# A change to a kernel

A Trainium2 kernel in raw Bass. Each change is traced through the code before it is run; then its result is given, and at the end why.

## The inputs

From the reference program:

~~~python
D_MODEL = 1024
BATCH = 1
SEQ = 256
DEPTH = 2
N_MEM = 256
EPS = 1e-6
NEG_INF = -1e30
Q_BLOCK = 128
DIFF_HEADS = 8
DIFF_QK_DIM = 64
DIFF_V_DIM = 2 * DIFF_QK_DIM
DIFF_QK_WIDTH = 2 * DIFF_HEADS * DIFF_QK_DIM
DIFF_WIDTH = DIFF_HEADS * DIFF_V_DIM
DIL_GROUPS = ((128, 1), (512, 4), (2048, 16))
N_DIL_GROUPS = len(DIL_GROUPS)
DIL_HEADS = 4
DIL_HEAD_DIM = 128
DIL_WIDTH = DIL_HEADS * DIL_HEAD_DIM
DIL_QKV_WIDTH = N_DIL_GROUPS * DIL_WIDTH
MEM_HEADS = 4
MEM_HEAD_DIM = 128
MEM_WIDTH = MEM_HEADS * MEM_HEAD_DIM
N_BRANCH = 3
REL_BUCKETS = 32
REL_MAX_DIST = 1024
N_BIAS_HEADS = DIFF_HEADS + N_DIL_GROUPS * DIL_HEADS
IN_SIZES = (DIFF_QK_WIDTH, DIFF_QK_WIDTH, DIFF_WIDTH, DIFF_WIDTH,
            DIL_QKV_WIDTH, DIL_QKV_WIDTH, DIL_QKV_WIDTH, DIL_WIDTH,
            MEM_WIDTH, MEM_WIDTH, N_BRANCH * D_MODEL)
N_IN = sum(IN_SIZES)
DEPTH_2 = 4
N_MIXERS = 3
HEAD_DIM = 64
RMS_EPS = 1e-6
SWA_Q_HEADS = D_MODEL // HEAD_DIM
SWA_KV_HEADS = SWA_Q_HEADS // 4
def setup_inputs(seed=0):
    out = dict(first_inputs(seed))
    for name, value in second_inputs(seed + 1).items():
        if name != "x":
            out[name + "_2"] = value
    return out
def setup_inputs(seed=0):
    import zlib
    import numpy as np
    out = dict(_drawn_inputs(seed))
    spreads = {}
    factors = {'g_norm': 3.313,
     'g_mem': 8.0,
     'swa_sinks_2': 8.0,
     'gla_b_gate_2': 5.036,
     'gla_head_norm_2': 5.271}
    for name, (base, spread) in spreads.items():
        noise = np.random.default_rng([zlib.crc32(name.encode()), seed]).standard_normal(out[name].shape)
        drawn = base * np.exp(spread * noise) if base else spread * noise
        out[name] = __import__('jax').numpy.asarray(drawn.astype(out[name].dtype))
    for name, factor in factors.items():
        out[name] = (out[name] * factor).astype(out[name].dtype)
    return out
~~~

## The kernel

This version passes the check below. Parts that the changes do not touch are left out, as marked.

~~~python
import math
from contextlib import ExitStack
import numpy as np
import concourse.bass as bass
from concourse import mybir
F32 = mybir.dt.float32
F32R = mybir.dt.float32r
ALU = mybir.AluOpType
ACT = mybir.ActivationFunctionType
AXX = mybir.AxisListType.X
P = 128
D = 1024
# ... lines 13 to 24 left out
COL = dict(gain=0, c=64, head=72)
# ... lines 26 to 101 left out
class Engine:
    def __init__(self, e):
        self.e, self.met = e, {}
    def wait_ge(self, sem, value):
        if self.e is not None and self.met.get(id(sem), 0) < value:
# ... lines 107 to 114 left out
    def activation(self, out, a, func, bias=0.0, scale=1.0, accum=None):
        return self.e.activation(out, a, func, bias=bias, scale=scale, accum_out=accum) if self.e else self
# ... lines 117 to 120 left out
    def tensor_scalar(self, out, a, s1, s2, op0, op1=None):
# ... lines 122 to 136 left out
        self.ps, self.S, self.W = ps, S, W
# ... lines 138 to 141 left out
        self.ps, self.S, self.W = s.ps[:, k, :], s.S[:, 520 * k:520 * k + 514], s.W[:, 768 * k:768 * k + 512]
# ... lines 143 to 146 left out
        self.tok = [[[], []] for _ in range(8)]
        self.tok_hi = [[[], []] for _ in range(8)]
        self.free = [[] for _ in range(8)]
# ... lines 150 to 173 left out
        self.kind, self.n, self.name, self.s, self.kw = kind, n, name, 0, kw
# ... lines 175 to 177 left out
        self.kw[k] = v
    def ev(self, engine, what):
        return engine + "_att", (self.name, what)
class Memory:
    def __init__(self, nc, ctx, I, C, out):
        def sb(name, shape, dt=F32):
            return ctx.enter_context(nc.sbuf_tensor(name, shape, dt))
        self.I, self.C, self.out = I, C, out
# ... lines 186 to 207 left out
        self.S = [sb(f"S{j}", [P, 1040]) for j in range(2)]
        self.W = [sb(f"W{j}", [P, 1536]) for j in range(2)]
        self.GB = [ctx.enter_context(nc.psum_tensor(f"G{i}", [P, 512], F32)) for i in range(4)]
# ... lines 211 to 214 left out
    res, at = [], 0
# ... lines 216 to 247 left out
    for hf in range(2):
# ... lines 249 to 264 left out
def layer2_pieces(I, l):
# ... lines 266 to 268 left out
    kind, j = l % 3, l // 3
# ... lines 270 to 320 left out
class Order:
    def __init__(self, M, tally, eng):
        self.M, self.e, self.at, self.up = M, Engine(eng), tally.at, tally.up
        self.HT, self.OT = TA(M.HTh, M.HTl), TA(M.OTh, M.OTl)
# ... lines 325 to 327 left out
        self.gfree, self.gheld, self.gnext = [[] for _ in range(4)], [False] * 4, 0
        self.pfree, self.pbusy = [[] for _ in range(NB)], [False] * NB
        self.smn, self.nid = 0, 0
        self.pend, self.live, self.place, self.age = [], [None] * 2, list(self.slots), 0
        self.stream = weight_stream(M.I)
        self.piece, self.half, self.halves, self.adaq, self.held, self.steps = 0, 0, [], [], 0, 0
        self.raw_free = [[] for _ in range(NRAW)]
# ... lines 335 to 341 stand in the diff
        self.seat, self.clk, self.loose = None, {"PE": 0, "DVE": 0, "ACT": 0}, []
        self.afree, self.aheld, self.bclk = [[] for _ in range(4)], [False] * 4, [0] * 8
# ... lines 344 to 351 left out
    def new(self, sem):
# ... lines 353 to 358 stand in the diff
        self.gnext += 1
        return g
# ... lines 361 to 366 left out
    def blk(self, n):
        return Blk(self, n)
    def mk_blk(self, n):
        def fits():
            return any(not any(self.pbusy[k:k + n]) for k in range(NB - n + 1)) and (
                self.pbusy.count(False) >= n + 2 or not self.busy())
        if self.seats and self.busy() and not fits():
            self.advance(lambda: fits() or not self.busy())
        return Blk(self, n)
    def busy(self):
        return bool(self.pend) or bool(self.loose) or any(x is not None for x in self.live)
    def spend(self, engine, us, ready=0):
        self.clk[engine] = max(self.clk[engine], ready) + us
        return self.clk[engine]
    def bank_ps(self, b):
        return self.M.GB[b][:, :] if b < 4 else self.M.AB[b // 2 - 2][:, b % 2, :]
    def bank_free(self, b):
        return self.gfree[b] if b < 4 else self.afree[b - 4]
# ... lines 385 to 390 left out
        self.bclk[b] = at
# ... lines 392 to 395 left out
    def room(self, what):
        if what in ("lg", "d", "s"):
            free = [(max(self.bclk[b], self.bclk[b + 1]), b) for b in self.pairs if not (self.aheld[b - 4] or self.aheld[b - 3])]
        else:
            free = [(self.bclk[b], b) for b in range(4) if not self.gheld[b]]
            free = free if len(free) > self.spare else []
            free = free + [(self.bclk[b], b) for b in range(4, 8)
                           if not self.aheld[b - 4] and (self.late() or b // 2 * 2 not in self.pairs)]
        return min(free) if free else (0, None)
# ... lines 405 to 421 stand in the diff
                        continue
                    at = max(at, soonest)
                can.append((at, u["age"], engine, us, bank, u))
# ... lines 425 to 427 left out
            at, _, engine, us, bank, u = min(can, key=lambda x: x[:2])
# ... lines 429 to 439 left out
    def queue(self, kind, name, ops, begin, **kw):
        self.age += 1
        kw.setdefault("there", lambda: True)
        return Unit(kind, len(ops), name, ops=ops, ends=[begin], age=self.age, b={}, **kw)
    def heads(self, name, t, bias=False, **kw):
        w = t + 1
        ops = [("PE", "lg", 0, (1.2 if bias else 0.75) * w, 0), ("DVE", "max", 0, 0.35 + 0.72 * w, 1),
# ... lines 447 to 451 left out
    def four(self, u, what, kc, b):
        sl, end = u["sl"], u["ends"][-1]
        if what in ("lg", "tr", "pv"):
# ... lines 455 to 468 left out
        elif what == "norm":
            self.hand_back(u["b"]["pv", 0], [u.ev("ve", "norm")], end)
            sl.S_free, sl.W_free = [u.ev("pe", f"tr{u['t']}")], [u.ev("pe", "pv")]
            st, out = u["st"], u["out"]
# ... lines 473 to 475 left out
            if out["n"] == 2:
                ops = [("PE", "tr", 0, 0.5, 0), ("ACT", "hi", 0, 0.62, 1), ("DVE", "lo", 0, 0.7, 2)]
# ... lines 478 to 507 left out
    def fetch(self):
        i = self.piece
        self.piece += 1
        kind, key, segs = self.stream[i]
# ... lines 512 to 557 left out
    def ada_sums(self, age=6):
        while self.adaq and self.steps - self.adaq[0][4] >= age and not all(self.gheld):
            l, u, b, acc, _ = self.adaq.pop(0)
# ... lines 561 to 573 left out
        self.gfree[g] = [have]
# ... lines 575 to 581 left out
        b, src = self.mk_blk(4), self.M.mrows[l, c:c + 8, :].rearrange("c p -> (c p)")
        b.tok = [self.load("POOL", f"mr{l}_{c}", b.a, src.unsqueeze(0).to_broadcast([P, D]), b.w + [self.mod_ev[l]])]
        return b
    def modulated(self, l, jn):
        return Norm(self, self.mod_row(l, 48 + 8 * jn), self.mod_row(l, 24 * jn))
    def gemm(self, A, b0, key, K, modes, evac):
        if self.seats:
            self.advance(lambda: self.gheld.count(False) > 2)
        gs = [self.gbank(), self.gbank()]
        nk = K // P
        for g in gs:
            self.gheld[g] = True
        for kk in range(0, nk, 2):
            end = kk == nk - 2
            n, lo = self.take(key)
            used, first = ("pe_w", n), ("pe_first", n)
            self.h_mm(A, b0 + kk, n % NSPL, lo, modes, gs, kk == 0, end, [self.gfree[g] for g in gs], used, first)
# ... lines 599 to 605 stand in the diff
                if end:
# ... lines 607 to 621 stand in the diff
        return f
    def ev_silu(self, blk):
        def f(g, ps, full):
            return self.silu2(blk, g, ps, full)
# ... lines 626 to 631 stand in the diff
    def load(self, queue, name, dst, src, waits=()):
        ev = (name, "in")
        self.h_load(queue, ev, dst, src, waits)
        return ev
    def mean(self, t, N):
        q, done = self.smc(1), self.new("ve_n")
# ... lines 638 to 641 left out
        done = self.new("po_r")
# ... lines 643 to 645 left out
        done = self.new("ac_sq")
# ... lines 647 to 652 left out
        c, done = slice(u * 512, u * 512 + 512), self.new("ve_n")
        self.h_xa(N.row[t].a[:, c], src, N.A.a[:, c], ready, N.A.tok + N.row[t].w, done)
        N.row[t].tok = N.row[t].tok + [done]
    def row_gain(self, name, src, queue="POOL"):
        b = self.mk_blk(4)
        b.tok = [self.load(queue, name, b.a, src.unsqueeze(0).to_broadcast([P, D]), b.w)]
# ... lines 659 to 661 left out
        mean, done = self.new("ve_n"), self.new("po_r")
# ... lines 663 to 668 left out
    def affine(self, t, c, g, tr, scol, bcol, ctok, hn=False):
        tmp, have = self.mk_blk(2), self.new("ac_tr" if c else "ve_tr")
        self.h_affine(g, tmp, c, hn, scol, bcol, tr, ctok, have)
        self.gfree[g] = [have]
        return tmp, have
    def split_tr(self, t, c, g, dst, tmp, have, const=1.0):
        hi, lo = self.new("ac_tr"), self.new("ve_tr")
        src = (self.M.GB[g][:, :] if tmp is None else tmp.a).rearrange("p (k q) -> p k q", k=4)
        self.h_split_tr(dst.hi[:, 4 * c:4 * c + 4, t * P:t * P + P], dst.lo[:, 4 * c:4 * c + 4, t * P:t * P + P],
                        src, const if tmp is None else None, have, dst.waits(4 * c, 4), hi, lo)
# ... lines 679 to 683 left out
    def to_T(self, src, ready, dst, scol=None, bcol=None, const=1.0, ctok=(), nk=8, hn=False):
# ... lines 685 to 747 left out
    def setup(self):
        M, I, C = self.M, self.M.I, self.M.C
# ... lines 750 to 760 left out
        for r0, r1, src in rows:
# ... lines 762 to 783 left out
        N = Norm(self, None)
# ... lines 785 to 791 left out
        self.gfree[g], self.gfree[g2] = [self.tcols], [self.tadb]
# ... lines 793 to 802 left out
        self.gfree[g] = [self.tbt]
        for b in (ohb, rbb):
            b.release([self.tbt, mm, self.tnlam])
    def write_scratch(self, after):
        self.scr.append(self.load("POOL", "scr", self.M.scratch,
                                  self.btb.a[0:20, :].unsqueeze(1).to_broadcast([20, P, 512]), [self.tbt, after]))
# ... lines 809 to 819 stand in the diff
            self.hold(b)
            if what == "lg":
                self.hold(b + 1)
    def let_go(self, u, what, kc, free):
        b = u["b"][what, kc]
        for k in (b, b + 1) if what == "lg" else (b,):
            self.hand_back(k, free, u["ends"][-1])
# ... lines 827 to 841 stand in the diff
            self.let_go(u, "pv", 0, [u.ev("ac", "sq"), u.ev("ve", "oc")])
        elif what == "y":
# ... lines 844 to 857 stand in the diff
        if what == "max":
            u["nm"], u["su"], u["nm2"], u["rc"] = (self.smc(2) for _ in range(4))
# ... lines 860 to 866 stand in the diff
        elif what == "o":
            self.let_go(u, "pv", 0, [u.ev("ve", "o")])
        elif what == "lo":
            self.OT.write(h, 1, [u.ev("ve", "lo")])
            u["tmp"].release([u.ev("ve", "lo")])
# ... lines 872 to 878 stand in the diff
        self.grasp(u, what, kc, b)
        if what == "max":
            u["nm"], u["su"], u["rc"] = self.smc(1), self.smc(1), self.smc(1)
# ... lines 882 to 892 stand in the diff
            self.let_go(u, "pv", 0, [u.ev("ve", "o")])
        elif what == "lo":
            self.OT.write(4 + h, 1, [u.ev("ve", "lo")])
            u["tmp"].release([u.ev("ve", "lo")])
# ... lines 897 to 903 stand in the diff
        if what in ("d", "s"):
# ... lines 905 to 917 left out
        if what in ("e", "m"):
# ... lines 919 to 927 left out
    def fin(self, u, what, kc, b):
# ... lines 929 to 939 left out
        elif what == "y":
# ... lines 941 to 943 left out
            if len(out["ready"]) == 2:
                ops = [("PE", "tr", 0, 0.5, 0), ("ACT", "hi", 0, 0.9, 1), ("DVE", "lo", 0, 0.9, 2)]
                for t in range(2):
                    self.loose.append(self.queue("bring", u.name + ("o", t), ops, end, next=None, ready=out["ready"],
                                                 src=out["R"].a[:, t * 512:t * 512 + 512], t=t, u=out["u"], st=out["st"], blk=None,
                                                 scol=self.M.cols[:, COL["head"]:COL["head"] + 2]))
    def mem_kv(self, l, mb, blks, ready):
        M = self.M
        gm = self.gm
        done = [[self.new("ve_n"), self.new("ve_n")] for t in range(2)]
# ... lines 954 to 962 left out
        B = {"k": self.mk_blk(4)}
        used = self.gemm(self.OT, 0, ("mkv", l, 0), D, "FF", self.ev_copy(B["k"]))
# ... lines 965 to 969 left out
    def layer1_head(self, l):
        b4 = self.mk_blk(4)
        return b4, self.apart(self.HT, ("dil", l, 0, 3), self.ev_copy(b4))
    def layer1(self, l):
        M, I = self.M, self.M.I
        HT, OT, gemm = self.HT, self.OT, self.gemm
        if l == 0:
# ... lines 977 to 979 left out
            N = Norm(self, self.gn)
# ... lines 981 to 989 left out
            b4, first = self.layer1_head(0)
            for t in range(2):
                for i in range(4):
                    first(t, i)
# ... lines 994 to 1001 stand in the diff
        gemm(HT, 0, ("mg", l), D, "FF", self.ev_silu(B["g"]))
        st = {"n": 0}
        tail = [("ACT", "hi", 0, 0.4, -1), ("DVE", "lo", 0, 0.45, -1)]
        ops = [("PE", "lg", 0, 0.95, -1), ("DVE", "max", 0, 0.9, -1), ("ACT", "exp", 0, 1.0, -1), ("DVE", "w", 0, 0.9, -1),
               ("PE", "tr", 0, 0.5, -1), ("ACT", "cp", 0, 0.62, -1), ("PE", "pv", 0, 0.9, -1), ("DVE", "o", 0, 0.45, -1)] + tail
        for h in range(4):
            self.pend.append(self.queue("mem", ("mem", l, h), ops, self.clk["PE"] + 0.7, h=h, B=B, st=st,
                                        there=lambda what: True))
        sts = [st]
        for pr in range(2):
            b1 = self.mk_blk(4)
            gemm(HT, 0, ("dil", l, pr, 0), D, "FF", self.ev_copy(b1))
            b2 = self.mk_blk(4)
            gemm(HT, 0, ("dil", l, pr, 1), D, "FF", self.ev_copy(b2))
            b3 = self.mk_blk(4)
            gemm(HT, 0, ("dil", l, pr, 2), D, "FF", self.ev_copy(b3))
            if pr:
                b4 = self.mk_blk(4)
                gemm(HT, 0, ("dil", l, pr, 3), D, "TT", self.ev_copy(b4))
            b5 = self.mk_blk(4)
            copy5, silu5 = self.ev_copy(b5), self.ev_silu(b5)
            gemm(HT, 0, ("dil", l, pr, 4), D, "TF",
                 lambda g, ps, full, c=copy5, s=silu5: (c, s)[g](g, ps, full))
            blk = {"q": [b1.a[:, n * 256:n * 256 + 256] for n in range(4)] + [b2.a[:, n * 256:n * 256 + 256] for n in range(2)],
# ... lines 1026 to 1032 stand in the diff
            for t in range(2):
                ops += [("PE", "lg", t, 1.35, -1), ("DVE", "max", t, 2.3, -1), ("ACT", "exp", t, 1.0, -1), ("DVE", "w", t, 0.85, -1),
                        ("PE", "tr", 2 * t, 0.5, -1), ("ACT", "cp", 2 * t, 0.62, -1), ("PE", "tr", 2 * t + 1, 0.3, len(ops) + 4),
                        ("ACT", "cp", 2 * t + 1, 0.4, -1)]
            ops += [("PE", "pv", 0, 2.65, -1), ("DVE", "o", 0, 0.45, -1)] + tail
            for hh in (2 * pr, 2 * pr + 1):
                self.pend.append(self.queue("dil", ("dil", l, hh), ops, self.clk["PE"] + 0.7, h=hh, B=blk, st=st2,
                                            there=lambda what: True))
        merged = self.mk_blk(8)
        mg = merged.a.rearrange("p (t d) -> p t d", t=2)
        mtok = {}
        def gate_of(i, u):
# ... lines 1045 to 1050 stand in the diff
            gemm(HT, 0, ("gate", l, i, u), D, "TT", ev)
            return gb
        def y_of(key, b0, K, u, gb, first):
# ... lines 1054 to 1059 stand in the diff
                added = None if first else self.new("ve_ev" if end else "po_ev")
                self.h_gate(m, gq, ps[:, :], full, gb.tok, merged.w if first else [], gated, mtok.get((g, u)), added, end)
                mtok[(g, u)] = gated if first else added
                last.append(mtok[(g, u)])
                if len(last) == 2:
                    gb.release(last)
                return [gated]
# ... lines 1067 to 1069 left out
        for u in range(2):
            gb = gate_of(2, u)
            self.advance(lambda: sts[0]["n"] == 4)
            y_of(("ym", l, u), 0, 512, u, gb, True)
        to, blocks = {"n": [0, 0]}, {"free": False}
        for hf in range(2):
            qb = self.mk_blk(4)
# ... lines 1077 to 1092 stand in the diff
            if u == 1 and l == 0:
                mb = [self.mk_blk(4), self.mk_blk(4)]
# ... lines 1095 to 1105 left out
        N = Norm(self, self.row_gain("gn1", I["g_norm"][1]) if l == 0 else None)
# ... lines 1107 to 1123 left out
        gb = self.row_gain("gf", I["g_final"])
        N2 = self.modulated(0, 0)
        head, then = self.swa_head(0), self.normed(N2)
        def make(t):
            ends = self.final_norm(t, N, gb, lambda u: M.X[:, t, u * 512:u * 512 + 512])
# ... lines 1129 to 1136 left out
    def final_norm(self, t, N, gb, dst):
        r, tr = self.rstd(*self.mean(t, N))
        ends = [self.new("ve_n"), self.new("ve_n")]
# ... lines 1140 to 1143 left out
    def residual(self, gb, u, t, ps, full, N, late=False):
# ... lines 1145 to 1162 left out
    def swa_head(self, l):
        M, j = self.M, l // 3
# ... lines 1165 to 1183 left out
        def ev_kv(t, ps, full):
# ... lines 1185 to 1187 left out
            kvb.tok = kvb.tok + [done, copied]
            self.soon.append([3, lambda: kv_T(t, done)])
# ... lines 1190 to 1202 stand in the diff
        self.advance(lambda: not self.busy())
        self.place[:], self.live[:], self.seats = self.slots, [None] * 2, False
        for j in range(2):
            self.slots[j].ps_free = self.afree[2 * j] + self.afree[2 * j + 1]
    def swa_layer(self, l):
        cb, msk, snk, tms, tsk, kvb, kT, rope_bank = self.swah
        st = {"t": [], "n": [0, 0]}
# ... lines 1210 to 1246 left out
        src = wb.a[:, 0:P].rearrange("p (c n) -> p c n", n=16)
# ... lines 1248 to 1254 left out
        g, full = self.gbank(), self.new("pe_nar")
# ... lines 1256 to 1261 left out
    def gla_layer(self, l):
        M, V, R, st = self.M, [self.glaV, None], [None, None], {"n": [0, 0]}
# ... lines 1264 to 1271 left out
        g, full = self.narrow()
        F = {"g": g, "full": full, "aT": aT, "wg": wg, "tw": tw, "bgt": bgt, "tb": tb, "la": la, "tmp": tmp}
        self.h_glaz(0, F)
        self.gfree[g] = [("ve_gla", 0)]
# ... lines 1276 to 1291 left out
        for h in range(4):
            if h < 2:
                sl = self.slots[h]
                own, first = sl.W[:, 1024:1536], sl.W_free
            else:
                blk = self.mk_blk(2)
                own, first = blk.a, blk.w
# ... lines 1299 to 1333 left out
        M, vb, st = self.M, [self.foxv, None], {"t": [], "n": [0, 0]}
# ... lines 1335 to 1338 left out
        g, full = self.narrow()
        F = {"g": g, "full": full, "zt": zt, "fb": fb, "tbf": tbf, "z8": z8, "cum": cb.a, "tcm": tcm}
        self.h_foxz(0, F)
        self.gfree[g] = [("ve_fox", 0)]
# ... lines 1343 to 1356 left out
        done = []
# ... lines 1358 to 1381 left out
        self.pairs, self.spare = (4, 6), 1
# ... lines 1383 to 1391 left out
    def out_proj(self, l, end):
        gs = {}
# ... lines 1394 to 1412 left out
        gb = self.mod_row(l, 16)
        N = self.modulated(l, 1)
# ... lines 1415 to 1442 left out
        def ev(t, ps, full):
            tmp = self.mk_blk(2)
            tanh, gated, u = self.new("ac_ev"), self.new("ve_ev"), self.new("ve_ev")
            self.h_gu0(ps, tmp, act.a[:, t * 256:t * 256 + 256], full, act.w, tanh, gated, u)
            tmp.release([u])
            made.append(u)
            return [u]
        return self.apart(self.HT, ("gu", l, 0), ev)
    def ffn(self, l):
        M, OT = self.M, self.OT
        acc_free = self.slots[0].ps_free + self.slots[1].ps_free
        act, made = self.ffn0
        def act_T():
# ... lines 1456 to 1459 left out
            self.h_split_tr(OT.hi[:, 0:2, :].rearrange("p a c -> p (a c)"), OT.lo[:, 0:2, :].rearrange("p a c -> p (a c)"),
                            M.GB[g][:, :], 1.0, tr, OT.waits(0, 2), hi, lo)
# ... lines 1462 to 1472 left out
        for v in range(1, 11):
# ... lines 1474 to 1476 left out
            def ev(g, ps, full):
                if g == 0:
                    keep["g"] = self.new("ve_ev")
                    self.h_gu(0, ps[:, :], full, tmp, self.new("ac_ev"), keep["g"], None, None, None, None, False)
                    return [keep["g"]]
                u, hi, lo = self.new("ve_ev"), self.new("ac_ev"), self.new("ve_ev" if v == 10 else "po_ev")
                self.h_gu(1, ps[:, :], full, tmp, None, keep["g"], u, (b0, OT.waits(b0, 2)), hi, lo, v == 10)
                OT.write(b0, 2, [lo])
                keep["r"] = [lo]
                return [u]
            self.gemm(self.HT, 0, ("gu", l, v), D, "FF", ev)
            tmp.release(keep["r"])
            if v == 6:
                gb = self.mod_row(l, 40)
# ... lines 1491 to 1501 left out
            if v == 8:
                N = self.modulated(l + 1, 0) if l < 3 else Norm(self, self.row_gain("fn", M.I["final_norm_2"]))
# ... lines 1504 to 1544 left out
        M = self.M
# ... lines 1546 to 1554 left out
class Apart:
    def __init__(self, o, A, key, evac):
        self.o, self.A, self.key, self.evac, self.steps, self.ns, self.g, self.ahead = o, A, key, evac, 4, [], None, True
    def both(self):
        return [[lambda t=t, i=i: self(t, i) for i in ks] for t, ks in ((0, range(4)), (1, range(3)), (1, (3,)))]
    def __call__(self, t, i):
# ... lines 1561 to 1569 left out
        done = (("pe_first", "pe_w")[t], n)
        o.h_mm1(self.A, 2 * i, n % NSPL, lo, t, self.g, i == 0, i == 3, o.gfree[self.g], done)
        o.spend("PE", 1.36)
        if t:
            o.give(n, done)
            for b in (2 * i, 2 * i + 1):
                self.A.free[b] = [done]
            if o.seats:
                o.refill()
        if i == 3:
            o.gfree[self.g], o.gheld[self.g] = self.evac(t, o.M.GB[self.g], done), False
        o.tick()
class Blk:
    def __init__(self, o, n):
        fit = [k for k in range(NB - n + 1) if not any(o.pbusy[k:k + n])]
        if not fit:
# ... lines 1586 to 1591 left out
        self.tok = []
    def release(self, toks):
        for j in range(self.k, self.k + self.n):
            self.o.pbusy[j] = False
            self.o.pfree[j] = list(toks)
class Norm:
    def __init__(self, o, A, B=None):
        self.n4, self.A, self.B, self.nx, self.sq, self.row = o.smc(4), A, B, [[], []], [[], []], [None, None]
# ... lines 1600 to 1602 left out
        self.S, self.W = a[:, 0:1024], a[:, 1024:2304]
        self.S_free = self.W_free = [x for r in o.bias_free for x in r]
class TensorE(Order):
    def three(self, o, a, w, start, stop):
# ... lines 1607 to 1609 left out
    def h_mm(self, A, kb, s, lo, modes, gs, start, end, free, used, first):
        e, M = self.e, self.M
# ... lines 1612 to 1615 left out
        if modes == "TT":
            for t in range(2):
# ... lines 1618 to 1626 left out
                if t == 0 and end:
                    mm.then_inc(*self.up(first))
            mm.then_inc(*self.up(used))
# ... lines 1630 to 1647 left out
        mm.then_inc(*self.up(used))
    def h_mm1(self, A, kb, s, lo, t, g, start, end, free, done):
        e, M = self.e, self.M
# ... lines 1651 to 1665 left out
        e, M = self.e, self.M
# ... lines 1667 to 1674 left out
        e, M = self.e, self.M
# ... lines 1676 to 1681 left out
        e, M = self.e, self.M
# ... lines 1683 to 1690 left out
        e, M = self.e, self.M
# ... lines 1692 to 1697 left out
    def h_btab(self, g, rbt, oh, dmk, btb, ready, tdm, mm, done):
        e, M = self.e, self.M
        for t in ready:
            e.wait_ge(*self.at(t))
        e.matmul(M.GB[g][0:20, :], rbt, oh, True, True).then_inc(*self.up(mm))
    def h_mod_T(self, g, b, l, free, ready, tr, have):
        e, M = self.e, self.M
        for t in free + [ready, self.tid]:
            e.wait_ge(*self.at(t))
        e.transpose(M.GB[g][0:64, 0:P], M.mod[:, 64 * l:64 * l + 64], M.ident[:, :]).then_inc(*self.up(tr))
    def h_kvT(self, g, t, kvb, ready, kT, free, tr, done):
        e, M = self.e, self.M
# ... lines 1710 to 1717 left out
        e, M = self.e, self.M
# ... lines 1719 to 1724 left out
    def h_narrow(self, g, lo, free, full):
        e, M, HT = self.e, self.M, self.HT
# ... lines 1727 to 1736 left out
        e, M = self.e, self.M
# ... lines 1738 to 1753 left out
        e, M = self.e, self.M
# ... lines 1755 to 1759 left out
    def h_down(self, b, s, lo, free, start, used):
        e, M, OT = self.e, self.M, self.OT
# ... lines 1762 to 1768 left out
        mm.then_inc(*self.up(used))
    def h_down1(self, t, ns, b, s, lo, end, done):
        e, M, OT = self.e, self.M, self.OT
# ... lines 1772 to 1778 left out
    def h_diff(self, u, what):
        e, M, sl, j = self.e, self.M, u["sl"], u["h"] % 4
# ... lines 1781 to 1791 left out
        elif what == "tr":
# ... lines 1793 to 1798 left out
                    c = kc * 256 + t * P
                    mm = e.transpose(self.bank_ps(b)[:, c:c + P], S[:, 0, t, kc * P:kc * P + P], M.ident[:, :])
# ... lines 1801 to 1808 stand in the diff
                    c = kc * 256 + t * P
                    mm = e.matmul(self.bank_ps(b)[:, t * P:t * P + P], sl.W[:, c:c + P], vv[:, kc, :], kc == 0, kc == 1)
            mm.then_inc(*self.up(u.ev("pe", "pv")))
    def h_mem(self, u, what):
        e, M, sl, h, B = self.e, self.M, u["sl"], u["h"], u["B"]
# ... lines 1814 to 1839 left out
    def h_dil(self, u, what, kc):
        e, M, sl, hh, B = self.e, self.M, u["sl"], u["h"], u["B"]
        j = hh % 2
        W = sl.W[:, :].rearrange("p (n q) -> p n q", n=6)
# ... lines 1844 to 1870 left out
    def h_four(self, u, what, kc):
        e, M, sl, t = self.e, self.M, u["sl"], u["t"]
        K = (t + 1) * P
# ... lines 1874 to 1917 left out
            mm = e.transpose(self.bank_ps(b)[:, k * P:k * P + P], u["src"][:, k * P:k * P + P], self.M.ident[:, :])
        mm.then_inc(*self.up(u.ev("pe", "tr")))
    def h_gla(self, u, what):
        e, M, sl, h, t = self.e, self.M, u["sl"], u["h"], u["t"]
# ... lines 1922 to 1958 left out
class ScalarE(Order):
# ... lines 1960 to 2008 left out
    def h_split_tr(self, hi_ap, lo_ap, src, const, have, free, hi, lo):
# ... lines 2010 to 2013 left out
        e.activation(hi_ap, src, ACT.Copy, scale=1.0 if const is None else const).then_inc(*self.up(hi))
    def h_mod_T(self, g, b, l, free, ready, tr, have):
# ... lines 2016 to 2019 left out
        e.activation(b.a[0:64, 0:P], self.M.GB[g][0:64, 0:P], ACT.Copy).then_inc(*self.up(have))
    def h_kvT(self, g, t, kvb, ready, kT, free, tr, done):
# ... lines 2022 to 2024 left out
        e.activation(kT.a.rearrange("p (n c) -> p n c", n=4)[:, :, t * P:t * P + P],
                     self.M.GB[g][:, :].rearrange("p (n c) -> p n c", n=4), ACT.Copy).then_inc(*self.up(done))
# ... lines 2027 to 2037 left out
    def soft_log(self, tmp, ready, key):
# ... lines 2039 to 2042 left out
        e.activation(tmp, tmp, ACT.Ln, bias=1.0).then_inc(*self.up(("ac_log", (key, 1))))
# ... lines 2044 to 2047 left out
    def h_foxz(self, i, F):
        e, M = self.e, self.M
        if i == 1:
            self.soft_log(F["fb"].a[:, 64:96], ("ve_log", "fox"), "fox")
        elif i == 3:
            for t in [("pe_fox", 3)] + self.w16_free:
                e.wait_ge(*self.at(t))
            e.activation(M.w16[:, :], M.GB[F["g"]][:, 0:256], ACT.Copy).then_inc(*self.up(("ac_fox", 3)))
# ... lines 2056 to 2072 left out
        b0, free = dst
# ... lines 2074 to 2118 left out
    def h_dil(self, u, what, kc):
# ... lines 2120 to 2124 left out
        elif what == "cp":
# ... lines 2126 to 2129 left out
            W = sl.W[:, :].rearrange("p (n q) -> p n q", n=6)
# ... lines 2131 to 2142 left out
        e, M, sl, t = self.e, self.M, u["sl"], u["t"]
        K = (t + 1) * P
# ... lines 2145 to 2163 left out
        src = self.bank_ps(u["b"]["tr", 0]).rearrange("p (n c) -> p n c", n=4)
# ... lines 2165 to 2203 left out
class VectorE(Order):
# ... lines 2205 to 2209 left out
        e, M = self.e, self.M
# ... lines 2211 to 2228 left out
    def h_ada_sum(self, g, b, acc, free, summed, l, u, done):
        e, M = self.e, self.M
# ... lines 2231 to 2233 left out
        e.tensor_tensor(M.mod[:, m:m + 4], M.GB[g][:, 0:4], M.adb[:, c:c + 4], ALU.add).then_inc(*self.up(done))
# ... lines 2235 to 2238 left out
    def h_gate(self, m, gq, ps, full, ready, free, gated, prev, added, end):
# ... lines 2240 to 2243 left out
        e.scalar_tensor_tensor(m if added is None else gq, gq, 1.0, ps, ALU.add, ALU.mult).then_inc(*self.up(gated))
# ... lines 2245 to 2248 left out
    def h_mean(self, q, s0, s1, ready, done):
# ... lines 2250 to 2252 left out
        e.tensor_scalar(q, s0, s1, EPS, ALU.add, ALU.add).then_inc(*self.up(done))
# ... lines 2254 to 2268 left out
    def h_cols(self, g, g2, vr, ab, ready, trs, tcols, tadb, th, tanh, tc8):
        e, M = self.e, self.M
        ccol = M.cols[:, COL["c"]:COL["c"] + 8]
        e.wait_ge(*self.at(trs))
        e.tensor_copy(M.cols[:, :], M.GB[g][:, 0:80]).then_inc(*self.up(tcols))
        e.tensor_copy(M.adb[:, :], M.GB[g2][:, 0:192]).then_inc(*self.up(tadb))
# ... lines 2275 to 2293 left out
    def h_btab(self, g, rbt, oh, dmk, btb, ready, tdm, mm, done):
        e, M = self.e, self.M
# ... lines 2296 to 2299 left out
        e.tensor_tensor(btb.a[0:20, :], M.GB[g][0:20, :], dmk, ALU.add).then_inc(*self.up(done))
# ... lines 2301 to 2303 left out
        e, M = self.e, self.M
# ... lines 2305 to 2338 left out
        e, M = self.e, self.M
# ... lines 2340 to 2361 left out
        e, M = self.e, self.M
# ... lines 2363 to 2369 left out
    def h_glaz(self, i, F):
        e, M, la, tmp = self.e, self.M, F["la"], F["tmp"]
        if i == 0:
            for t in [F["full"]] + F["aT"].w:
                e.wait_ge(*self.at(t))
            e.tensor_copy(F["aT"].a[0:16, :], M.GB[F["g"]][0:16, 0:256]).then_inc(*self.up(("ve_gla", 0)))
# ... lines 2376 to 2379 left out
        for t in range(2):
            z, size = la.a[:, t * 512:t * 512 + 512], tmp.a[:, t * 512:t * 512 + 512]
            if i == 1:
                e.wait_ge(*self.at(("pe_gla", t)))
                e.tensor_tensor(z, M.GB[F["gs"][t]][:, :], F["bgt"].a, ALU.add).then_inc(*self.up(("ve_gla", (1, t))))
# ... lines 2385 to 2391 left out
    def h_foxz(self, i, F):
        e, M = self.e, self.M
        fb = F["fb"].a
        z, bf, tp = (fb[:, 32 * n:32 * n + 32] for n in range(3))
        if i == 0:
            for t in [F["full"]] + F["zt"].w:
                e.wait_ge(*self.at(t))
            e.tensor_copy(F["zt"].a[0:16, :], M.GB[F["g"]][0:16, 0:256]).then_inc(*self.up(("ve_fox", 0)))
# ... lines 2400 to 2450 left out
                            ALU.subtract).then_inc(*self.up(lo))
# ... lines 2452 to 2458 stand in the diff
                e.wait_ge(*self.at(x))
            for t in range(2):
# ... lines 2461 to 2466 left out
        elif what == "w":
# ... lines 2468 to 2477 left out
                op = e.scalar_tensor_tensor(S[:, 0, t, :], S[:, 0, t, :], rc[:, t:t + 1], S[:, 1, t, :], ALU.mult, ALU.add)
# ... lines 2479 to 2484 stand in the diff
            rs, tr = u["rs"]
# ... lines 2486 to 2494 stand in the diff
    def h_mem(self, u, what):
        e, sl, h, B = self.e, u["sl"], u["h"], u["B"]
# ... lines 2497 to 2524 left out
    def h_dil(self, u, what, kc):
        e, M, sl, hh, B = self.e, self.M, u["sl"], u["h"], u["B"]
# ... lines 2527 to 2553 left out
    def h_four(self, u, what, kc):
        e, M, sl, t = self.e, self.M, u["sl"], u["t"]
        K = (t + 1) * P
# ... lines 2557 to 2569 left out
            e.tensor_tensor(ds, snk, nm, ALU.add).then_inc(*self.up(u.ev("ve", "max")))
        elif what == "norm":
            e.wait_ge(*self.at(u.ev("ac", "exp")))
# ... lines 2573 to 2587 left out
        src = self.bank_ps(u["b"]["tr", 0]).rearrange("p (n c) -> p n c", n=4)
# ... lines 2589 to 2594 left out
                op = e.scalar_tensor_tensor(lo[:, i], src[:, i], u["scol"][:, i:i + 1], hi[:, i], ALU.mult, ALU.subtract)
# ... lines 2596 to 2642 left out
class GpSimdE(Order):
    def h_load(self, queue, ev, dst, src, waits):
# ... lines 2645 to 2680 left out
        b0, free = dst
# ... lines 2682 to 2685 left out
class SyncE(Order):
    def h_load(self, queue, ev, dst, src, waits):
# ... lines 2688 to 2695 left out
        for n, (at, width, src) in enumerate(segs):
# ... lines 2697 to 2703 left out
        M = Memory(nc, ctx, I, C, out)
# ... lines 2705 to 2739 left out
~~~

## The check

Each version is built for the chip and then run in the instruction-level simulator with its race detector on. The run must end, and the outputs must be finite and agree with the reference within bounds. A version can fail by a data race, a semaphore race, a deadlock, NaN or inf, wrong values, a read of memory that it has not written, or a refusal by the build. The simulator fills memory that was never written with NaN and refuses most reads of bytes that still belong to an earlier tile.

## Change 1, to the kernel above

~~~diff
--- before.py
+++ after.py
@@ -335,7 +335,7 @@
         self.spl_free = [[] for _ in range(NSPL)]
         self.acc = None
         self.modq, self.mod_ev, self.deferred, self.scr = [], {}, [], []
-        self.bias_free = [[] for _ in range(6)]
+        self.bias_free, self.bias_at = [[] for _ in range(6)], list(range(6))
         self.w16_free = []
         self.mkvb = []
         self.later, self.rests, self.early, self.soon, self.seats = [], [], None, [], False
@@ -353,6 +353,10 @@
         self.nid += 1
         return sem, self.nid
     def gbank(self):
+        if self.seats:
+            g = min((self.bclk[g], (g - self.gnext) % 4, g) for g in range(4) if not self.gheld[g])[2]
+            self.gnext = g + 1
+            return g
         while self.gheld[self.gnext % 4]:
             self.gnext += 1
         g = self.gnext % 4
@@ -405,17 +409,17 @@
     def advance(self, done=None):
         while done is None or not done():
             for j in range(len(self.place)):
-                if self.live[j] is None and self.pend:
+                if self.live[j] is None and self.pend and self.biased(self.pend[0]):
                     u = self.live[j] = self.pend.pop(0)
                     u["sl"], u["j"] = self.place[j], j
-                    if u.kind in ("diff", "dil"):
-                        self.get_bias(u)
+            if self.pend:
+                self.biased(self.pend[0])
             can = []
             for u in [u for u in self.live if u is not None] + self.loose:
                 engine, what, kc, us, after = u["ops"][u.s]
                 if what in ("pv", "y") and not u["there"](what) or what == "tr" and u.kind == "bring" and not u["there"]():
                     continue
-                at, bank = max(u["ends"][u.s if after < 0 else after] + 0.1, self.clk[engine]), None
+                at, bank = max(u["ends"][u.s if after < 0 else after] + (self.slack if engine == "PE" else 0.1), self.clk[engine]), None
                 if what in ("lg", "tr", "pv", "d", "s", "x"):
                     soonest, bank = self.room(what)
                     if bank is None:
@@ -599,7 +603,7 @@
             self.give(n, used)
             self.spend("PE", 2.75)
             if end and modes == "TT":
-                self.gfree[gs[0]], self.gheld[gs[0]] = evac(0, self.M.GB[gs[0]], first), False
+                self.evacuate(gs[0], evac, 0, first)
             if kk == 2 and self.deferred:
                 self.deferred.pop()()
             if kk % 4 == 2:
@@ -607,15 +611,19 @@
                     for b in range(b0, b0 + nk):
                         A.free[b] = [used]
                     for g in range(modes == "TT", 2):
-                        self.gfree[gs[g]], self.gheld[gs[g]] = evac(g, self.M.GB[gs[g]], used), False
+                        self.evacuate(gs[g], evac, g, used)
                 self.ada_sums()
             if kk == 4 and self.modq:
                 self.mod_rows()
             self.tick()
         return used
+    def evacuate(self, b, evac, g, full):
+        self.gfree[b], self.gheld[b] = evac(g, self.M.GB[b], full), False
+        self.bclk[b] = max(self.clk["PE"] + 0.7, self.clk["ACT"])
     def ev_copy(self, blk):
         def f(g, ps, full):
             done = self.new("ac_ev")
+            self.spend("ACT", 0.62, self.clk["PE"])
             self.h_copy(blk.a[:, g * 512:g * 512 + 512], ps[:, :], full, blk.w, done)
             blk.tok = blk.tok + [done]
             return [done]
@@ -626,6 +634,7 @@
         return f
     def silu2(self, blk, g, ps, full):
         done = self.new("ve_ev")
+        self.spend("DVE", 0.7, self.spend("ACT", 0.62, self.clk["PE"]))
         self.h_silu(blk.a[:, g * 512:g * 512 + 512], ps[:, :], full, blk.w, self.new("ac_ev"), done)
         blk.tok = blk.tok + [done]
         return [done]
@@ -809,11 +818,22 @@
     def get_bias(self, u):
         u["bias"] = []
         for i, h in enumerate([u["h"]] if u.kind == "diff" else [8 + gi * 4 + u["h"] for gi in range(3)]):
-            r = 3 * u["j"] + i
+            r = self.bias_at.pop(0)
             src = bass.AP(self.M.scratch.tensor, h * P * 512 + 127, [[511, P], [1, 384]])
             ev = (f"bias{r}", (u.name, i))
             self.h_bias(r, src, self.scr[0], self.bias_free[r], ev)
             u["bias"].append((r, ev))
+    def biased(self, u):
+        n = {"diff": 1, "dil": 3}.get(u.kind, 0)
+        if n and "bias" not in u.kw:
+            if len(self.bias_at) < n:
+                return False
+            self.get_bias(u)
+        return True
+    def no_bias(self, u, free):
+        for r, _ in u["bias"]:
+            self.bias_free[r] = free
+            self.bias_at.append(r)
     def grasp(self, u, what, kc, b):
         if b is not None:
             u["b"][what, kc] = b
@@ -827,15 +847,20 @@
     def diff(self, u, what, kc, b):
         sl, hs = u["sl"], u["hs"]
         self.grasp(u, what, kc, b)
-        if what == "max":
+        if what == "lg":
+            hs["lg"] += 1
+        elif what == "max":
             u["nm"], u["su"], u["rc"], u["r1"] = self.smc(4), self.smc(4), self.smc(4), self.smc(2)
             u["ss"], u["rs2"] = self.smc(2), self.smc(2)
         elif what == "mean":
             u["rs"] = self.rstd_of(u["ss"], 2, 1.0 / P, u.ev("ac", "sq"))
         self.h_diff(u, what)
-        if what == "max":
+        if what == "lg" and hs["lg"] == 4:
+            u["q"].release([u.ev("pe", "lg")])
+            u["k"].release([u.ev("pe", "lg")])
+        elif what == "max":
             self.let_go(u, "lg", 0, [u.ev("ve", "s")])
-            self.bias_free[u["bias"][0][0]] = [u.ev("ve", "s")]
+            self.no_bias(u, [u.ev("ve", "s")])
         elif what == "cp":
             self.let_go(u, "tr", 0, [u.ev("ac", "w")])
         elif what == "oc":
@@ -844,14 +869,12 @@
             sl.S_free, sl.W_free = [u.ev("pe", "tr")], [u.ev("pe", "pv"), u.ev("ac", "sq")]
             hs["out"].append(u.ev("ve", "y"))
             if len(hs["out"]) == 4:
-                u["q"].release(hs["out"])
-                u["k"].release(hs["out"])
-                hs["g"].release(hs["out"])
+                hs["y"].release(hs["out"])
                 ops = [("PE", "tr", 0, 0.5, 0), ("ACT", "hi", 0, 0.62, 1), ("DVE", "lo", 0, 0.7, 2)]
                 for t in range(2):
                     self.loose.append(self.queue("bring", u.name + ("o", t), ops, u["ends"][-1], next=None, ready=hs["out"],
-                                                 src=u["v"].a[:, t * 512:t * 512 + 512], t=t, u=hs["u"], st=hs["st"],
-                                                 blk=u["v"] if t else None, scol=None, there=hs["free"]))
+                                                 src=hs["pv"].a[:, t * 512:t * 512 + 512], t=t, u=hs["u"], st=hs["st"],
+                                                 blk=hs["pv"] if t else None, scol=None, there=hs["free"]))
     def mem(self, u, what, kc, b):
         sl, B, h = u["sl"], u["B"], u["h"]
         self.grasp(u, what, kc, b)
@@ -860,7 +883,12 @@
         elif what == "o":
             u["tmp"] = self.blk(1)
         self.h_mem(u, what)
-        if what == "exp":
+        if what == "lg":
+            B["lg"] += 1
+            if B["lg"] == 4:
+                B["q"].release([u.ev("pe", "lg")])
+                B["k"].release([u.ev("pe", "lg")])
+        elif what == "exp":
             self.let_go(u, "lg", 0, [u.ev("ac", "e")])
         elif what == "cp":
             self.let_go(u, "tr", 0, [u.ev("ac", "w")])
@@ -872,7 +900,7 @@
             sl.S_free, sl.W_free = [u.ev("pe", "tr")], [u.ev("pe", "pv")]
             u["st"]["n"] += 1
             if u["st"]["n"] == 4:
-                for b in (B["q"], B["k"], B["v"], B["g"]):
+                for b in (B["v"], B["g"]):
                     b.release([u.ev("ve", "o"), u.ev("pe", "pv")])
     def dil(self, u, what, kc, b):
         sl, B, h = u["sl"], u["B"], u["h"]
@@ -882,11 +910,15 @@
         elif what == "o":
             u["tmp"] = self.blk(1)
         self.h_dil(u, what, kc)
-        if what == "max":
+        if what == "lg":
+            B["lg"] += 1
+            if B["lg"] == 4:
+                for b in B["qk"]:
+                    b.release([u.ev("pe", "lg1")])
+        elif what == "max":
             self.let_go(u, "lg", kc, [u.ev("ve", f"s{kc}")])
             if kc:
-                for r, _ in u["bias"]:
-                    self.bias_free[r] = [u.ev("ve", "s1")]
+                self.no_bias(u, [u.ev("ve", "s1")])
         elif what == "cp":
             self.let_go(u, "tr", kc, [u.ev("ac", f"w{kc}")])
         elif what == "o":
@@ -897,7 +929,7 @@
             sl.S_free, sl.W_free = [u.ev("pe", "tr3")], [u.ev("pe", "pv")]
             u["st"]["n"] += 1
             if u["st"]["n"] == 2:
-                for b in B["all"]:
+                for b in B["vg"]:
                     b.release([u.ev("ve", "o"), u.ev("pe", "pv")])
     def gla(self, u, what, kc, b):
         sl, end, t = u["sl"], u["ends"][-1], u["t"]
@@ -994,8 +1026,8 @@
         else:
             b4 = self.b4
         B = self.mkvb.pop(0)
-        self.sit((4, 6), 1, False)
-        B["q"], B["g"] = self.mk_blk(4), self.mk_blk(4)
+        self.sit((4, 6), 1, False, 0.7)
+        B["q"], B["g"], B["lg"] = self.mk_blk(4), self.mk_blk(4), 0
         gemm(HT, 0, ("mq", l), D, "FF", self.ev_copy(B["q"]))
         if l == 0:
             self.btb.release(self.scr)
@@ -1026,7 +1058,7 @@
                    "k": [b3.a[:, n * 256:n * 256 + 256] for n in range(4)] + [b2.a[:, 512 + n * 256:768 + n * 256] for n in range(2)],
                    "v": b4.a, "v2": b5.a, "g": [b5.a[:, 512 + n * 256:768 + n * 256] for n in range(2)],
                    "qk_tok": b1.tok + b2.tok + b3.tok, "v_tok": b4.tok + b5.tok, "g_tok": b5.tok,
-                   "all": [b1, b2, b3, b4, b5]}
+                   "qk": [b1, b2, b3], "vg": [b4, b5], "lg": 0}
             st2 = {"n": 0}
             sts.append(st2)
             ops = []
@@ -1045,6 +1077,7 @@
             gb = self.mk_blk(4)
             def ev(g, ps, full):
                 done = self.new("ac_ev")
+                self.spend("ACT", 0.62, self.clk["PE"])
                 self.h_tanh(gb.a[:, g * 512:g * 512 + 512], ps[:, :], full, gb.w, done)
                 gb.tok = gb.tok + [done]
                 return [done]
@@ -1054,6 +1087,7 @@
             last = []
             def ev(g, ps, full):
                 gated = self.new("ve_ev")
+                self.spend("DVE", 0.7, self.clk["PE"])
                 m = mg[:, g, u * 512:u * 512 + 512]
                 gq = gb.a[:, g * 512:g * 512 + 512]
                 end = key[0] == "ya"
@@ -1077,16 +1111,17 @@
             gemm(HT, 0, ("diff", l, hf, 0), D, "FF", self.ev_copy(qb))
             kb = self.mk_blk(4)
             gemm(HT, 0, ("diff", l, hf, 1), D, "FF", self.ev_copy(kb))
-            vb, gb = self.mk_blk(4), self.mk_blk(4)
-            hs = {"g": gb, "out": [], "u": hf, "st": to, "free": lambda: blocks["free"]}
+            hs = {"out": [], "lg": 0, "u": hf, "st": to, "free": lambda: blocks["free"]}
             ops = [("PE", "lg", 0, 0.95, -1), ("DVE", "max", 0, 2.75, -1), ("ACT", "exp", 0, 1.9, -1), ("DVE", "w", 0, 2.1, -1),
                    ("PE", "tr", 0, 0.5, -1), ("ACT", "cp", 0, 0.62, -1), ("PE", "pv", 0, 0.9, -1), ("ACT", "sq", 0, 0.6, -1),
                    ("DVE", "oc", 0, 0.45, 7), ("DVE", "mean", 0, 0.25, 8), ("DVE", "y", 0, 1.9, 10)]
             for h in range(4 * hf, 4 * hf + 4):
-                self.pend.append(self.queue("diff", ("diff", l, h), ops, self.clk["PE"] + 0.7, l=l, h=h, q=qb, k=kb, v=vb, hs=hs,
-                                            there=lambda what, x={"pv": vb, "y": gb}: len(x[what].tok) == 2))
-            gemm(HT, 0, ("diff", l, hf, 2), D, "TT", self.ev_copy(vb))
-            gemm(HT, 0, ("diff", l, hf, 3), D, "TT", self.ev_silu(gb))
+                self.pend.append(self.queue("diff", ("diff", l, h), ops, self.clk["PE"] + 0.7, l=l, h=h, q=qb, k=kb, hs=hs,
+                                            there=lambda what, x=hs: what in x and len(x[what].tok) == 2))
+            hs["pv"] = self.mk_blk(4)
+            gemm(HT, 0, ("diff", l, hf, 2), D, "TT", self.ev_copy(hs["pv"]))
+            hs["y"] = self.mk_blk(4)
+            gemm(HT, 0, ("diff", l, hf, 3), D, "TT", self.ev_silu(hs["y"]))
         self.advance(lambda: all(s["n"] == 2 for s in sts[1:]))
         for u in range(2):
             gb = gate_of(1, u)
@@ -1190,13 +1225,13 @@
             return [copied]
         self.swah = cb, msk, snk, tms, tsk, kvb, kT, rope_bank
         return self.apart(self.HT, ("swa", l, 2), ev_kv)
-    def sit(self, pairs, spare, three=True):
+    def sit(self, pairs, spare, three=True, slack=0.1):
         assert not self.busy()
         if three and self.seat is None:
             self.seat = Seat(self)
         self.place[:] = self.slots + [self.seat] if three else self.slots
         self.live[:], self.seats, self.spare = [None] * len(self.place), True, spare
-        self.pairs = pairs
+        self.pairs, self.slack = pairs, slack
         self.clk, self.bclk = {"PE": 0, "DVE": 0, "ACT": 0}, [0] * 8
         self.afree = [list(self.slots[k // 2].ps_free) for k in range(4)]
     def rise(self):
@@ -1801,8 +1836,8 @@
             mm.then_inc(*self.up(u.ev("pe", "tr")))
         elif what == "pv":
             b = u["b"]["pv", 0]
-            vv = u["v"].a.rearrange("p (t e) -> p t e", t=2)[:, :, j * P:j * P + P]
-            for x in [u.ev("ac", "w")] + u["v"].tok + self.bank_free(b):
+            vv = u["hs"]["pv"].a.rearrange("p (t e) -> p t e", t=2)[:, :, j * P:j * P + P]
+            for x in [u.ev("ac", "w")] + u["hs"]["pv"].tok + self.bank_free(b):
                 e.wait_ge(*self.at(x))
             for t in range(2):
                 for kc in range(2):
@@ -2452,7 +2487,6 @@
     def h_diff(self, u, what):
         e, M, sl, l, j = self.e, self.M, u["sl"], u["l"], u["h"] % 4
         S = sl.S[:, 0:1024].rearrange("p (m t k) -> p m t k", t=2, m=2)
-        vv = u["v"].a.rearrange("p (t e) -> p t e", t=2)[:, :, j * P:j * P + P]
         if what == "max":
             (r, tb), lg = u["bias"][0], M.AB[u["b"]["lg", 0] // 2 - 2]
             for x in [u.ev("pe", "lg"), tb] + sl.S_free:
@@ -2479,6 +2513,7 @@
             op.then_inc(*self.up(u.ev("ve", "w")))
         elif what == "oc":
             e.wait_ge(*self.at(u.ev("ac", "sq")))
+            vv = u["hs"]["pv"].a.rearrange("p (t e) -> p t e", t=2)[:, :, j * P:j * P + P]
             e.tensor_copy(vv, self.bank_ps(u["b"]["pv", 0])[:, 0:256].rearrange("p (t e) -> p t e",
                                                                               t=2)).then_inc(*self.up(u.ev("ve", "oc")))
         elif what == "y":
@@ -2486,9 +2521,10 @@
             e.wait_ge(*self.at(tr))
             e.tensor_scalar(u["rs2"], rs, 0.5 * (1.0 - LAM_INIT[l]), None, ALU.mult).then_inc(*self.up(u.ev("ve", "o")))
             e.wait_ge(*self.at(u.ev("ve", "o")))
-            for t in u["hs"]["g"].tok:
+            for t in u["hs"]["y"].tok:
                 e.wait_ge(*self.at(t))
-            gg = u["hs"]["g"].a.rearrange("p (t e) -> p t e", t=2)[:, :, j * P:j * P + P]
+            vv = u["hs"]["pv"].a.rearrange("p (t e) -> p t e", t=2)[:, :, j * P:j * P + P]
+            gg = u["hs"]["y"].a.rearrange("p (t e) -> p t e", t=2)[:, :, j * P:j * P + P]
             for t in range(2):
                 op = e.scalar_tensor_tensor(vv[:, t, :], vv[:, t, :], u["rs2"][:, t:t + 1], gg[:, t, :], ALU.mult, ALU.mult)
             op.then_inc(*self.up(u.ev("ve", "y")))
~~~

### Trace

1. Hunks in order.
- Init: `bias_at` is a free list over six bias buffers.
- `gbank`: with `self.seats` set, it picks from banks 0–3 by `bclk`.
- `advance`: bias loads may run ahead through `biased`; PE readiness uses `self.slack`.
- `gemm`: evacuation goes through `evacuate`, which sets `bclk[b]`; `ev_copy`, `silu2` and two `ev` functions add `spend`.
- `get_bias`, `biased`, `no_bias`: bias buffers become a pool.
- `diff`, `mem`, `dil`: q and k blocks are released after the fourth `lg`.
- `layer1`: `B["lg"]`, `"qk"`, `"vg"`, and `hs["pv"]`/`hs["y"]` allocated after queueing.
- `sit`: stores `slack`.
- `h_diff` on PE and DVE: reads `hs["pv"]` and `hs["y"]`.

2. Bias pool. Does a refill overwrite a bias still in use? `get_bias` pops `r` and passes `self.bias_free[r]` as the wait list. `no_bias` sets that list to the `ve` `s` event after the last reading `max`, and only then appends `r`. A dil takes three, so two dils take 0–5. A third sees `len(self.bias_at) < n` and stays in `pend` until one `max` at kc=1 returns three. A live unit always reaches its `max` without another bias, so the pool refills. `self.scr[0]` must exist first. `self.btb.release(self.scr)` comes before the first dil is queued, and where the scratch is written is not fully printed. Nothing shown breaks.

3. Early release of q and k. Is the last-issued `lg` enough to cover the other three? For dil, four `lg` steps come from two heads with t=0 and 1. Each unit issues its t=0 before its t=1, so the fourth overall is some unit's t=1, which matches `u.ev("pe", "lg1")`. The Trainium skill's TensorE page states that matmuls start and complete in program order, so that event covers the earlier three. The `lg` bodies are left out, so the event name itself cannot be read here.

4. Late `pv` and `y` blocks. Who sets the names before a read? `there` is `what in x and len(x[what].tok) == 2`, so the `pv` step waits until `hs["pv"]` exists with both copies issued, and `y` likewise. `oc` follows `pv` in the same unit and reads `hs["pv"]`. Moving `vv` out of the top of the DVE `h_diff` is needed, because at `max` the key may be missing. Whether `mk_blk(4)` finds room depends on `NB` and on what `advance` does with an empty `can`; both are left out.

5. `gbank`. The callers matter: `gs = [self.gbank(), self.gbank()]`, and only afterwards `for g in gs: self.gheld[g] = True`. The old body moved `gnext` past the returned bank, so the second call gave another one. Does the new body do so? Its key is `(self.bclk[g], (g - self.gnext) % 4, g)`. `gnext = g + 1` moves only the second field, and neither `gheld` nor `bclk` changes between the calls. The banks differ only if the minimum `bclk` is tied.

6. First trips in `layer1`, l=0. `sit` sets `clk` to zeros and `bclk` to `[0] * 8`. Take `gnext` at 0 mod 4 and nothing else held; another start only renames banks.
- `mq`: all ties, so g=0, then `gnext`=1 and g=1. Four trips (kk=0,2,4,6) at 2.75 give PE=11.0. `evacuate` for half 0: `ev_copy` makes ACT=11.62, so `bclk[0]`=max(11.7, 11.62)=11.7. For half 1: ACT=12.24, so `bclk[1]`=12.24.
- `mg`: banks 2 and 3 tie at 0, so gs=[2,3]. PE=22.0, `bclk[2]`=22.7, `bclk[3]`=23.24.
- The mem units are queued after this, so none has run yet. `gemm` for `("dil", 0, 0, 0)`: its `advance` condition `gheld.count(False) > 2` is met at once. First call: minimum 11.7, bank 0. Second call: bank 0 is unheld and still 11.7, against 12.24. Result: gs=[0,0].

7. Does anything rescue this? `gheld[g] = True` is set twice on bank 0; the choice is not checked. Held banks elsewhere only shrink the candidates. Later, `hand_back` and `evacuate` leave clock values that normally differ, so the pair stays equal for most following gemms. A bank already used gets a larger value, and the next strict minimum is again one bank.

8. Effect in mode "FF". Both 512-column halves accumulate in one PSUM bank, at the same columns. The PSUM page says a `first_mm` matmul overwrites its outputs and later ones add where the bit is set, so the halves are mixed. Both evacuations wait on `used`, so this first case gives wrong q data silently, with no unordered access visible. The body of that branch is left out, but both halves are read back from `M.GB[0]`.

9. Effect in mode "TT". The printed lines are `if t == 0 and end: mm.then_inc(*self.up(first))` inside `for t in range(2)`, and `self.evacuate(gs[0], evac, 0, first)`. The evacuation of half 0 therefore waits only for the end of t=0, and PE carries on with t=1. With gs equal, ScalarE reads bank b through `h_copy` or `h_tanh` while PE writes the t=1 matmuls to the same bank and partitions. Could a wait hold t=1 back? The lists passed are `[self.gfree[g] for g in gs]`, taken before this evacuation exists, so its `done` is not among them. The read and the writes are unordered. The PSUM page names this pairing, a TensorE write with a ScalarE read on one bank and quadrant, as a collision.

10. Where a TT gemm meets it. `("dil", l, 1, 3)` is TT, both `gate_of` calls for branch 2 are TT, and each hf has two TT gemms (`diff` pieces 2 and 3). By then the bank clocks come from sums of 2.75, 0.62 and unit durations at different moments, so a tie in every one of these is very unlikely. Several duplicated TT gemms occur in layer 0 alone.

11. Remaining places. `sit`'s `slack` only alters the modelled order. `evacuate` clears `gheld` at `first`, so a unit could also be given the duplicated bank early, a further symptom. The `spend` calls change no data.

12. Weighing. The fault certain from the code is that two unheld `gbank` calls return one bank. It first corrupts values in an FF gemm, but those are compared only after the run. The TT gemms reach an unordered ScalarE read against PE writes of the same bank during the run, so the race detector is expected to stop first. Wrong values rank second, and a refusal over block space is a remote third. The forecast is failure by a data race on a PSUM bank.

Verdict before the run: it fails with a data race (chance of passing: 4 in 100).

### Result

The version failed with a data race.

~~~text
PsumBankConflict: PSUM bank conflict (core 0): Activation READ(G0) and the earlier PE WRITE(G0) both use PSUM bank 0, partitions 0-31, and nothing orders them: the earlier instruction is PE instruction #1226 and engine Activation is only synchronized with PE instructions through #1220.
Prior Instruction I-1399 :  PE Matmult out=[dt.float32@G0_set:[[512, 128], [1, 512]]] in=[dt.float32r@whi_set+2560:[[7168, 128], [1, 512]], dt.float32r@HTl_set+1920:[[2048, 128], [1, 128]]] start_tensor_calc=False stop_tensor_calc=True tile_size=(128, 128) tile_position=(0, 0)  update:S[s_pe_w]++1
Current Instruction I-14753 : ACT Activation wait:S[s_pe_first]>=6 out=[dt.float32@pool_set:[[11264, 128], [1, 512]]] in=[dt.float32@G0_set:[[512, 128], [1, 512]], 0, 1, 0] func=ActivationFunctionType.Copy  update:S[s_ac_ev]++1
~~~

## Trying a fix

Step 9 found this: the Activation Copy holds only `s_pe_first>=6` and PE through #1220, while PE Matmult #1226 still writes G0. Steps 5 and 6 give the origin. Placing the cure inside `gbank` keeps any two consecutive calls apart, left-out callers included.

~~~diff
--- before.py
+++ after.py
@@ -355,5 +355,5 @@
     def gbank(self):
         if self.seats:
-            g = min((self.bclk[g], (g - self.gnext) % 4, g) for g in range(4) if not self.gheld[g])[2]
+            g = min(((g - self.gnext) % 4 == 3, self.bclk[g], (g - self.gnext) % 4, g) for g in range(4) if not self.gheld[g])[3]
             self.gnext = g + 1
             return g
~~~

After a pick, `gnext = g + 1` gives that bank offset 3, so it now ranks behind every other unheld bank. `gemm` asks for more than two unheld banks, so its pair is distinct; the clock still chooses among the rest. Remaining risks are a left-out caller that keeps a bank unheld across several picks, block space under the later `hs` blocks, and a dil event name that is not printed. These weigh moderately. Chance of passing: 82 in 100.

The patched version passed the check.

The pass confirms that the repeated pick from `gbank` was the fault; the rest of the change passed only together with the patch, which was not run on a chip. The patch cures the fault and gives up the least clock only where the bank picked last has it. "any two consecutive calls apart" is too wide: if one bank alone is unheld, it comes back twice, so the words on left-out callers guess. The dil name is printed, `u.ev("pe", "lg1")`, and step 3 quotes it although it says that the name cannot be read; its increment is not printed. In `Apart`, the `i == 3` line still leaves `bclk` stale, which affects the modelled order.

## Why change 1 failed

The rule is the PSUM page's: a TensorE write and a ScalarE read may not meet in one bank and quadrant unordered. Formerly `self.gnext += 1` in `gbank` kept the two banks of a `gemm` apart, so the early evacuation of a "TT" half never met the other half's writes. On a chip the results would be harmed too: the page gives `PSUM_COLLISION` with wrong reads, and one bank cannot hold both halves anyway.

The trace in hindsight. Steps 5 and 9 decided it, and both hold. Step 11's bank handed out early has no place in a "TT" gemm with K of 1024: at the last `kk` the two `evacuate` calls follow one another with no unit step between. Recounted for step 6: 4 × 2.75 = 11.0; `bclk` 11.7 and 12.24, then 22.7 and 23.24, so bank 0 is the strict minimum.

Step 6 assumed that nothing between the gemms, `mk_blk` or `tick`, moves a bank clock; those bodies are partly left out. Step 8 rested on the unprinted "FF" body; its wrong values were never observed, but the patched version removes their cause too. Step 7's "most following gemms" and step 10's unlikely ties and "several" were guesses; the result shows at least one duplicated TT gemm. The open doubts of steps 2 to 4, about the bias pool, early q and k release and late blocks, concern code that the repair leaves alone, and the patched version passes the simulator with it.

To carry over. When an allocator changes from round robin to picking the best free entry, check whether callers that take two entries mark the first as held before asking for the second.
